# A change to a kernel

A Trainium2 kernel in Tile for eight cores. Each change is traced through the code before it is run; then its result is given, and at the end why.

## The reference

~~~python
import math
import jax, jax.numpy as jnp
from jax import lax
import numpy as np
D_MODEL = 1024
BATCH = 1
SEQ = 1024
DEPTH = 2
N_A = max(1, DEPTH // 2)
N_B = DEPTH - N_A
D_CONV = D_MODEL
CONV_K = 3
N_HEADS = 16
HEAD_DIM = D_MODEL // N_HEADS
D_ATTN = N_HEADS * HEAD_DIM
Q_BLOCK = 128
EPS = 1e-6
kernel_name = "yoco_shortconv_stickbreaking_adaln"
def rmsnorm(x, g):
    xf = x.astype(jnp.float32)
    y = xf * lax.rsqrt(jnp.mean(xf * xf, axis=-1, keepdims=True) + EPS)
    return (y * g.astype(jnp.float32)).astype(x.dtype)
def modulation(c, w, b, n):
    m = jax.nn.silu(c) @ w + b
    return jnp.split(m, n, axis=-1)
def modulated_norm(x, g, shift, scale):
    return rmsnorm(x, g) * (1.0 + scale[:, None, :]) + shift[:, None, :]
def causal_dwconv(u, w):
    return lax.conv_general_dilated(
        u, w[:, None, :].astype(u.dtype), window_strides=(1,),
        padding=[(CONV_K - 1, 0)], dimension_numbers=("NWC", "WIO", "NWC"),
        feature_group_count=u.shape[-1])
def short_conv_layer(x, c, mod_w, mod_b, norm_g, w_in, conv_w, w_out):
    shift, scale, gate = modulation(c, mod_w, mod_b, 3)
    h = modulated_norm(x, norm_g, shift, scale)
    proj = h @ w_in
    b_gate, c_gate, u, z = jnp.split(proj, 4, axis=-1)
    y = b_gate * causal_dwconv(c_gate * u, conv_w)
    y = y * jax.nn.silu(z)
    return x + gate[:, None, :] * (y @ w_out)
def stick_breaking_attention(q, k, v):
    seq = q.shape[2]
    inv_sqrt_d = 1.0 / math.sqrt(q.shape[-1])
    outs = []
    for i in range(seq // Q_BLOCK):
        q0 = i * Q_BLOCK
        kend = q0 + Q_BLOCK
        qb = q[:, :, q0:kend].astype(jnp.float32)
        kb = k[:, :, :kend].astype(jnp.float32)
        vb = v[:, :, :kend]
        z = jnp.einsum('bhqd,bhkd->bhqk', qb, kb) * inv_sqrt_d
        qpos = q0 + jnp.arange(Q_BLOCK)[:, None]
        kpos = jnp.arange(kend)[None, :]
        mask = kpos < qpos
        log_beta = jax.nn.log_sigmoid(z)
        log_1m_beta = jnp.where(mask, log_beta - z, 0.0)
        suffix = lax.cumsum(log_1m_beta, axis=3, reverse=True) - log_1m_beta
        a = jnp.where(mask, jnp.exp(log_beta + suffix), 0.0)
        outs.append(jnp.einsum('bhqk,bhkd->bhqd', a.astype(vb.dtype), vb))
    return jnp.concatenate(outs, axis=2)
def split_heads(t):
    b, s, _ = t.shape
    return t.reshape(b, s, N_HEADS, HEAD_DIM).transpose(0, 2, 1, 3)
def stick_breaking_layer(x, c, k, v, mod_w, mod_b, norm_g, w_qz, w_out):
    shift, scale, gate = modulation(c, mod_w, mod_b, 3)
    h = modulated_norm(x, norm_g, shift, scale)
    proj = h @ w_qz
    q, z = jnp.split(proj, 2, axis=-1)
    o = stick_breaking_attention(split_heads(q), k, v)
    b, _, s, _ = o.shape
    o = o.transpose(0, 2, 1, 3).reshape(b, s, D_ATTN)
    o = o * jax.nn.silu(z)
    return x + gate[:, None, :] * (o @ w_out)
def setup_float32(seed: int = 0) -> dict:
    key = jax.random.key(0)
    ks = jax.random.split(key, 20)
    D = D_MODEL
    nrm = lambda k, shape, s: jax.random.normal(k, shape, jnp.float32) * s
    return {
        "x": nrm(ks[0], (BATCH, SEQ, D), 1.0),
        "c": nrm(ks[1], (BATCH, D), 1.0),
        "a_mod_w": nrm(ks[2], (N_A, D, 3 * D), 0.02),
        "a_mod_b": nrm(ks[3], (N_A, 3 * D), 0.01),
        "a_norm_g": 1.0 + nrm(ks[4], (N_A, D), 0.02),
        "a_w_in": nrm(ks[5], (N_A, D, 4 * D_CONV), D ** -0.5),
        "a_conv_w": nrm(ks[6], (N_A, CONV_K, D_CONV), CONV_K ** -0.5),
        "a_w_out": nrm(ks[7], (N_A, D_CONV, D), D_CONV ** -0.5),
        "kv_mod_w": nrm(ks[8], (D, 2 * D), 0.02),
        "kv_mod_b": nrm(ks[9], (2 * D,), 0.01),
        "kv_norm_g": 1.0 + nrm(ks[10], (D,), 0.02),
        "w_kv": nrm(ks[11], (D, 2 * D_ATTN), D ** -0.5),
        "b_mod_w": nrm(ks[12], (N_B, D, 3 * D), 0.02),
        "b_mod_b": nrm(ks[13], (N_B, 3 * D), 0.01),
        "b_norm_g": 1.0 + nrm(ks[14], (N_B, D), 0.02),
        "b_w_qz": nrm(ks[15], (N_B, D, 2 * D_ATTN), D ** -0.5),
        "b_w_out": nrm(ks[16], (N_B, D_ATTN, D), D_ATTN ** -0.5),
        "final_norm_g": 1.0 + nrm(ks[17], (D,), 0.02),
    }
def reference_float32(x, c, a_mod_w, a_mod_b, a_norm_g, a_w_in, a_conv_w, a_w_out,
              kv_mod_w, kv_mod_b, kv_norm_g, w_kv,
              b_mod_w, b_mod_b, b_norm_g, b_w_qz, b_w_out, final_norm_g):
    k = v = None
    for layer in range(DEPTH):
        if layer < N_A:
            x = short_conv_layer(x, c, a_mod_w[layer], a_mod_b[layer], a_norm_g[layer],
                                 a_w_in[layer], a_conv_w[layer], a_w_out[layer])
        else:
            if layer == N_A:
                kv_shift, kv_scale = modulation(c, kv_mod_w, kv_mod_b, 2)
                hkv = modulated_norm(x, kv_norm_g, kv_shift, kv_scale)
                k_flat, v_flat = jnp.split(hkv @ w_kv, 2, axis=-1)
                k, v = split_heads(k_flat), split_heads(v_flat)
            j = layer - N_A
            x = stick_breaking_layer(x, c, k, v, b_mod_w[j], b_mod_b[j], b_norm_g[j],
                                     b_w_qz[j], b_w_out[j])
    return rmsnorm(x, final_norm_g)
_drawn_inputs = setup_float32
def setup_float32(seed=0):
    import zlib
    import numpy as np
    out = dict(_drawn_inputs(seed))
    spreads = {}
    factors = {'a_mod_b': 3.91,
     'a_norm_g': 3.72,
     'kv_mod_b': 8.0,
     'kv_norm_g': 8.0,
     'b_mod_b': 8.0,
     'b_norm_g': 8.0,
     'final_norm_g': 2.885}
    for name, (base, spread) in spreads.items():
        noise = np.random.default_rng([zlib.crc32(name.encode()), seed]).standard_normal(out[name].shape)
        drawn = base * np.exp(spread * noise) if base else spread * noise
        out[name] = __import__('jax').numpy.asarray(drawn.astype(out[name].dtype))
    for name, factor in factors.items():
        out[name] = (out[name] * factor).astype(out[name].dtype)
    return out
def setup_inputs():
    return {k: jnp.asarray(v).astype(jnp.bfloat16) for k, v in setup_float32(0).items()}
def reference(**inputs):
    out = reference_float32(**{k: v.astype(jnp.float32) for k, v in inputs.items()})
    return jax.tree.map(lambda v: v.astype(jnp.bfloat16), out)
~~~

## The kernel

This version passes the check below. Parts that the changes do not touch are left out, as marked.

~~~python
from concourse import mybir, bass
AF = mybir.ActivationFunctionType
OP = mybir.AluOpType
AX = mybir.AxisListType
bf = mybir.dt.bfloat16
f16 = mybir.dt.float16
f32 = mybir.dt.float32
RG = [list(range(8))]
EPS = 1e-6
def input_shard_spec():
    ax = ("core_a", "core_b", "hbm")
    return {
# ... lines 13 to 19 left out
def kernel(tc, ins, outs):
    nc = tc.nc
    ins = {k: t[tuple(slice(None) for _ in t.shape)] for k, t in ins.items()}
    PS = bass.MemoryType.PSUM
    with (
        tc.tile_pool(name="sb", bufs=1) as sb,
        tc.tile_pool(name="wk", bufs=2) as wk,
        tc.tile_pool(name="pbig", bufs=2, space=PS) as pbig,
        tc.tile_pool(name="pt", bufs=2, space=PS) as pt,
        tc.tile_pool(name="pm", bufs=1, space=PS) as pmm,
        tc.manual_schedule(),
    ):
        x = ins["x"][0]
        out = outs[0][0]
        queue = []
        def bulk(dst, src, depth=3):
            d = nc.sync.dma_start(out=dst, in_=src)
            if len(queue) >= depth:
                tc.add_manual_dep(
                    d.ins, queue[-depth].ins.name,
                    mybir.DependencyInfo(mybir.DependencyClass.Sync, mybir.DependencyReason.DATA),
                    reason="bounds the transfers in flight",
                )
            queue.append(d)
            return d
# ... lines 45 to 56 left out
        nc.scalar.dma_start(out=vecs[0:8, :], in_=rows8(ins["c"][0]))
        bmoda = sb.tile([1, 384], bf, name="bmoda")
        nc.scalar.dma_start(out=bmoda[:], in_=ins["a_mod_b"])
        nc.scalar.dma_start(out=vecs[8:16, :], in_=rows8(ins["a_norm_g"][0]))
        wam = sb.tile([128, 8, 384], bf, name="wam", tag="s6")
        amw = kxn(ins["a_mod_w"][0])
        for k0, k1 in ((0, 3), (3, 6), (6, 8)):
            bulk(wam[:, k0:k1], amw[:, k0:k1])
# ... lines 65 to 67 left out
        xtt = sb.tile([128, 4, 1024], bf, name="xtt", tag="s8x")
        xh = sb.tile([4, 1024], bf, name="xh")
        def load_x(s, j):
            bulk(xtt[:, 2 * s + j, :], x[bass.ds(hh * 256 + (512 * s + 128 * j), 128), :])
        wins = [sb.tile([128, 8, 2, 256], bf, name=f"win{i}", tag=("s8a", "s8b")[i]) for i in range(2)]
        winv = ins["a_w_in"][0].rearrange("(a p) (g c) -> p a g c", p=128, g=4)
        def load_win(i, j):
            src = (2, 1, 3, 0)[2 * i + j]
            for k0 in (0, 4):
                bulk(wins[i][:, k0:k0 + 4, j], winv[:, k0:k0 + 4, src, bass.ds(g4 * 256, 256)])
        load_x(0, 0)
        load_x(0, 1)
        load_win(0, 0)
        load_win(0, 1)
        load_x(1, 0)
        load_x(1, 1)
        nc.sync.dma_start(out=xh[0:2, :], in_=x[bass.ds(hh * 254, 2), :])
        nc.sync.dma_start(out=xh[2:4, :], in_=x[bass.ds(hh * 256 + 510, 2), :])
        cwr = sb.tile([3, 256], bf, name="cwr")
        nc.sync.dma_start(out=cwr[:], in_=ins["a_conv_w"][0][:, bass.ds(g4 * 256, 256)])
        load_win(1, 0)
        load_win(1, 1)
        wkm = sb.tile([128, 8, 640], bf, name="wkm")
        kmw = kxn(ins["kv_mod_w"])
        bmw = kxn(ins["b_mod_w"][0])
        nc.sync.dma_start(out=vecs2[0:8, :], in_=rows8(ins["kv_norm_g"]))
        nc.sync.dma_start(out=vecs2[8:16, :], in_=rows8(ins["b_norm_g"][0]))
        bmodb = sb.tile([1, 640], bf, name="bmodb")
        nc.sync.dma_start(out=bmodb[:, 0:256], in_=ins["kv_mod_b"].unsqueeze(0))
        nc.sync.dma_start(out=bmodb[:, 256:640], in_=ins["b_mod_b"])
        for k0 in (0, 4):
            bulk(wkm[:, k0:k0 + 4, 0:256], kmw[:, k0:k0 + 4])
        for k0, k1 in ((0, 3), (3, 6), (6, 8)):
            bulk(wkm[:, k0:k1, 256:640], bmw[:, k0:k1])
# ... lines 102 to 108 stand in the diff
                bulk(wao[:, k0:k0 + 4, o * 256:(o + 1) * 256], aow[:, k0:k0 + 4, o * 256:(o + 1) * 256])
        wp = sb.tile([128, 8, 4, 128], bf, name="wp")
        wqv = ins["b_w_qz"][0].rearrange("(a p) (g c) -> p a g c", p=128, g=2)
        wkv = ins["w_kv"].rearrange("(a p) (g c) -> p a g c", p=128, g=2)
        for g in (2, 0, 3, 1):
# ... lines 114 to 121 stand in the diff
                out=gfin[c * 32:(c + 1) * 32, :],
                in_=ins["final_norm_g"][c * 256:(c + 1) * 256].unsqueeze(0).broadcast_to([32, 256]),
            )
        ident = sb.tile([128, 128], bf, name="ident")
        nc.gpsimd.memset(ident[:], 0.0)
        nc.gpsimd.affine_select(
            out=ident[:], in_=ident[:], compare_op=OP.not_equal, fill=1.0, base=0,
            pattern=[[-1, 128]], channel_multiplier=1,
        )
        identh = sb.tile([128, 128], f16, name="identh")
        nc.gpsimd.tensor_copy(identh[:], ident[:])
        mneg = sb.tile([128, 128], bf, name="mneg")
        nc.gpsimd.memset(mneg[:], 0.0)
        nc.gpsimd.affine_select(
            out=mneg[:], in_=mneg[:], compare_op=OP.is_ge, fill=-1e30, base=-1,
            pattern=[[-1, 128]], channel_multiplier=1,
        )
        mhalf = sb.tile([128, 1], f32, name="mhalf")
        nc.gpsimd.memset(mhalf[:], -0.5)
        ones = sb.tile([128, 128], f32, name="ones")
        nc.gpsimd.memset(ones[:], 1.0)
        onesq = sb.tile([128, 128], bf, name="onesq")
        nc.gpsimd.memset(onesq[:], 1.0)
        onesb = sb.tile([128, 2], bf, name="onesb")
        nc.gpsimd.memset(onesb[:, 0:1], 1.0)
        nc.gpsimd.memset(onesb[:, 1:2], 0.0)
        zero1 = sb.tile([128, 1], f32, name="zero1")
        nc.gpsimd.memset(zero1[:], 0.0)
        quad = sb.tile([128, 4, 32], f32, name="quad")
        nc.gpsimd.tensor_tensor(quad[:, 0], ident[:, 0:32], ident[:, 32:64], OP.add)
        nc.gpsimd.tensor_tensor(quad[:, 1], ident[:, 64:96], ident[:, 96:128], OP.add)
        nc.gpsimd.tensor_tensor(quad[:, 0], quad[:, 0], quad[:, 1], OP.add)
        for c in range(1, 4):
            nc.gpsimd.tensor_copy(quad[:, c], quad[:, 0])
        def keep_warm(n):
            ps = pmm.tile([128, 512], f32, name="mm")
            for _ in range(n):
                nc.tensor.matmul(ps[:], ident[:], idle[:], start=True, stop=True)
# ... lines 160 to 162 left out
        def rstd_of(ssq, n, name):
            ms = wk.tile([n, 1], f32, name=f"ms{name}")
            nc.vector.tensor_scalar(ms[:], ssq, 1.0 / 1024, EPS, op0=OP.mult, op1=OP.add)
            r = wk.tile([n, 1], f32, name=f"r{name}")
            nc.gpsimd.tensor_tensor(r[:], ms[:], mhalf[0:n, :], OP.pow)
            return r
        def hilo(src, shape, name):
            hl = sb.tile([*shape, 2], bf, name=name)
            nc.vector.tensor_copy(hl[..., 0], src)
            nc.vector.tensor_tensor(hl[..., 1], src, hl[..., 0], OP.subtract)
            return hl
        def interleave(*gens):
            gens = list(gens)
            while gens:
                gens = [g for g in gens if next(g, g) is not g]
        def exchange(dst, src, **kw):
            with tc.collective(replica_groups=RG, shared_outs=[dst], sems=1, **kw) as cc:
                (recv,) = cc.sems
                inc = cc.remote_dma_broadcast_einops(dst, src, remote_sem=recv, rearrange="R p S f -> S p R f")
                cc.wait_inc(recv, inc, acquire=[dst])
        def opened(dst, **kw):
            cm = tc.collective(replica_groups=RG, shared_outs=[dst], sems=1, **kw)
            cc = cm.__enter__()
            def send(src, **pattern):
                (recv,) = cc.sems
                inc = cc.remote_dma_broadcast_einops(dst, src, remote_sem=recv, **pattern)
                cc.wait_inc(recv, inc, acquire=[dst])
                cm.__exit__(None, None, None)
            return send
        GATHER = dict(repeat="R p f -> S p R f")
        SCATTER = dict(rearrange="R p S f -> S p R f")
        def gather(dst, src, **kw):
            with tc.collective(replica_groups=RG, shared_outs=[dst], sems=1, **kw) as cc:
                (recv,) = cc.sems
                inc = cc.remote_dma_broadcast_einops(dst, src, remote_sem=recv, repeat="R p f -> S p R f")
                cc.wait_inc(recv, inc, acquire=[dst])
        vc = sb.tile([128, 38], f32, name="vc")
        fl = sb.tile([128, 1], f32, name="fl")
        nc.vector.tensor_copy(fl[:], flags[:, bass.ds(vid, 1)])
        keep_warm(5)
        pv = pt.tile([128, 64], bf, name="t")
        nc.tensor.transpose(pv[:, 0:8], vecs[0:8, :], ident[0:8, 0:8])
        sc = sb.tile([128, 8], f32, name="sc")
        nc.scalar.activation(sc[:], pv[:, 0:8], AF.Silu)
        sc2 = hilo(sc[:], [128, 8], "sc2")
        keep_warm(3)
        def modulate(w, nblk, bias, name, **kw):
            every = sb.tile([128, 8, nblk], f32, name=name + "_all")
            send = opened(every[:], **kw)
            ps = pt.tile([128, nblk, 2], f32, name="t")
            for j in range(nblk):
                for k in range(8):
                    nc.tensor.matmul(ps[:, j, :], w[:, k, j * 128:(j + 1) * 128], sc2[:, k, :], start=(k == 0), stop=False)
                nc.tensor.matmul(
                    ps[:, j, :], bias[0:1, j * 128:(j + 1) * 128], onesb[0:1, :], start=False, stop=True
                )
            m = sb.tile([128, nblk], f32, name=name)
            nc.vector.tensor_reduce(m[:], ps[:], axis=AX.X, op=OP.add)
            send(m[:], **GATHER)
            return every
        moda = modulate(wam, 3, bmoda, "moda")[:].rearrange("p r j -> p (r j)")
# ... lines 224 to 230 stand in the diff
            nc.scalar.activation(junk[:], rows, AF.Square, accum_out=ssq[:])
            r = wk.tile([n, 1], f32, name="rx")
            nc.gpsimd.tensor_scalar(r[:], ssq[:], 1024 * EPS, None, op0=OP.add)
            nc.gpsimd.tensor_tensor(r[:], r[:], mhalf[0:n, :], OP.pow)
            xn = wk.tile([n, 1024], bf, name="xn")
            nc.vector.tensor_scalar(xn[:], rows, r[:], 32.0, op0=OP.mult, op1=OP.mult)
            return xn
        def modulated(dst, src, k):
            if k < 4:
                nc.scalar.activation(dst, src, AF.Identity, scale=gsa[:, k:k + 1], bias=sha[:, k:k + 1])
            else:
                nc.vector.tensor_scalar(dst, src, gsa[:, k:k + 1], sha[:, k:k + 1], op0=OP.mult, op1=OP.add)
        def transposed_x(p, xn):
            for k in range(8):
                nc.tensor.transpose(p[:, k], xn[:, k * 128:(k + 1) * 128], ident[:])
        xoT = sb.tile([128, 8, 128], bf, name="xoT")
        cwd = sb.tile([128, 6, 128], bf, name="cwd")
        cu = sb.tile([128, 2, 2, 258], bf, name="cu")
        x1T = [sb.tile([128, 8, 64], f32, name=f"x1T{h}") for h in range(2)]
        yrs = [sb.tile([128, 8, 2, 32], bf, name=f"yr{h}") for h in range(2)]
        x1hl = []
        xall = [sb.tile([128, 8, 8, 64], bf, name=f"xall{h}") for h in range(2)]
        def proj_a(ps, i, js, s):
            for cb in range(2):
                for n, k in enumerate((4, 0, 5, 1, 6, 2, 7, 3)):
                    for j in js:
                        nc.tensor.matmul(
                            ps[:, j, cb * 256:cb * 256 + 256], wins[i][:, k, j, cb * 128:cb * 128 + 128],
                            hT[:, k, 4 + s * 256:260 + s * 256], start=(n == 0), stop=(n == 7),
                        )
        def halo():
            ph = pmm.tile([128, 2, 2, 4], f32, name="po")
            for j in range(2):
                for cb in range(2):
                    for k in range(8):
                        nc.tensor.matmul(
                            ph[:, j, cb, :], wins[0][:, k, j, cb * 128:cb * 128 + 128], hT[:, k, 0:4],
# ... lines 268 to 272 left out
            nc.vector.tensor_tensor(ch[:], ph[:, 1], uh[:], OP.mult)
            nc.vector.tensor_scalar(cu[:, 0, :, 0:2], ch[:, :, 0:2], fl[:], None, op0=OP.mult)
            nc.vector.tensor_copy(cu[:, 1, :, 0:2], ch[:, :, 2:4])
        def conv(s, sz):
            pc = pmm.tile([128, 512], f32, name=("mm", "po")[s])
# ... lines 278 to 282 left out
            csz = wk.tile([128, 512], f32, name="csz")
            nc.vector.tensor_tensor(csz[:], pc[:], sz[:], OP.mult)
            return csz
        def gated_c(s, p1):
            u = wk.tile([128, 512], f32, name="u")
            nc.scalar.copy(u[:], p1[:, 0])
            nc.vector.tensor_tensor(
                cu[:, s, :, 2:258], p1[:, 1].rearrange("p (a b) -> p a b", a=2), u[:].rearrange("p (a b) -> p a b", a=2), OP.mult
            )
        def silu_z(p2):
            sz = wk.tile([128, 512], f32, name="sz")
            nc.scalar.activation(sz[:], p2[:, 0], AF.Silu)
            return sz
        def send_y(s, p2, csz, send):
            y = wk.tile([128, 8, 2, 32], bf, name="y", tag="k1")
            nc.vector.tensor_tensor(
                y[:], p2[:, 1].rearrange("p (c S t) -> p S c t", c=2, S=8), csz[:].rearrange("p (c S t) -> p S c t", c=2, S=8), OP.mult
            )
            send(y[:].rearrange("p r c t -> p r (c t)"), **SCATTER)
        def open_y(s):
            return opened(yrs[s][:].rearrange("p r c t -> p r (c t)"), stream=f"y{s}")
        def out_a(px, s, half):
            yr = yrs[s]
            for o in range(4):
                for k in range(8):
                    nc.tensor.matmul(
                        px[:, o, :], wao[:, k, (half * 4 + o) * 128:(half * 4 + o + 1) * 128],
                        yr[:].rearrange("p (a g) c t -> p g c a t", a=2)[:, k // 2, k % 2], start=(k == 0), stop=(k == 7)
                    )
        sqs = [sb.tile([128, 8, 64], bf, name=f"sq{s}") for s in range(2)]
        def residual(px, s, half):
            o = slice(half * 4, half * 4 + 4)
            x1 = x1T[s]
            nc.vector.tensor_tensor(x1[:, o], px[:], gatea[:, o].unsqueeze(2).broadcast_to([128, 4, 64]), OP.mult)
            nc.vector.tensor_tensor(x1[:, o], x1[:, o], xoT[:, o, s * 64:(s + 1) * 64], OP.add)
            nc.scalar.activation(sqs[s][:, o], x1[:, o], AF.Square)
        def rstd_1(s):
            pss = pbig.tile([64, 1], f32, name="big")
            for k in range(8):
                nc.tensor.matmul(pss[:], sqs[s][:, k, :], onesb[:, 0:1], start=(k == 0), stop=(k == 7))
            return rstd_of(pss[:], 64, "1")
        def spread(r):
            dg = wk.tile([64, 64], f32, name="dg")
            nc.vector.tensor_scalar(dg[:], ident[0:64, 0:64], r[:], None, op0=OP.mult)
# ... lines 327 to 335 stand in the diff
        keep_warm(5)
        p0a = pt.tile([128, 4, 256], bf, name="t")
        p0b = pt.tile([128, 4, 256], bf, name="t")
        xn0 = normed(xtt[:, 0, :], 128)
        xn1 = normed(xtt[:, 1, :], 128)
        pv2 = pmm.tile([128, 64], bf, name="po")
        nc.tensor.transpose(pv2[:, 0:16], vecs[0:16, :], ident[0:16, 0:16])
        nc.vector.tensor_copy(vc[:, 8:16], pv2[:, 8:16])
        for j, xn in ((0, xn0), (1, xn1)):
            for k in (4, 0, 5, 1, 6, 2, 7, 3):
                p = p0a if k < 4 else p0b
                nc.tensor.transpose(p[:, k % 4, j * 128:j * 128 + 128], xn[:, k * 128:(k + 1) * 128], ident[:])
        keep_warm(3)
        nc.vector.scalar_tensor_tensor(gsa[:], moda[:, 8:16], 1.0, vc[:, 8:16], OP.add, OP.mult)
        for k in range(8):
            modulated(hT[:, k, 4:260], (p0a if k < 4 else p0b)[:, k % 4, :], k)
        xn2 = normed(xtt[:, 2, :], 128)
        xn3 = normed(xtt[:, 3, :], 128)
        xnh = normed(xh[:], 4)
        p1 = pbig.tile([128, 2, 512], f32, name="big")
        proj_a(p1, 0, (0, 1), 0)
        gated_c(0, p1)
        p2 = pt.tile([128, 8, 128], bf, name="t")
        transposed_x(p2, xn2)
        p3 = pt.tile([128, 8, 128], bf, name="t")
        transposed_x(p3, xn3)
        ph = pmm.tile([128, 8, 4], bf, name="po")
        for k in range(8):
            nc.tensor.transpose(ph[:, k, :], xnh[:, k * 128:(k + 1) * 128], ident[0:4, 0:4])
        hh1 = sb.tile([128, 8, 4], f32, name="hh1")
        nc.vector.tensor_tensor(hh1[:], ph[:], gsa[:].unsqueeze(2).broadcast_to([128, 8, 4]), OP.mult)
        nc.vector.tensor_tensor(hT[:, :, 0:4], hh1[:], sha.unsqueeze(2).broadcast_to([128, 8, 4]), OP.add)
        pv3 = pmm.tile([128, 64], bf, name="mm")
        for cb in range(2):
            nc.tensor.transpose(pv3[:, cb * 4:cb * 4 + 3], cwr[:, cb * 128:(cb + 1) * 128], ident[0:3, 0:3])
        nc.vector.tensor_copy(vc[:, 32:38].rearrange("p (j c) -> p c j", c=2), pv3[:, 0:8].rearrange("p (c j) -> p c j", c=2)[:, :, 0:3])
        pz = pbig.tile([128, 2, 512], f32, name="big")
        proj_a(pz, 1, (0,), 0)
        for j, p in ((0, p2), (1, p3)):
            for k in range(8):
                dst, src = hT[:, k, 260 + 128 * j:388 + 128 * j], p[:, k, :]
                if j == 0:
                    nc.scalar.activation(dst, src, AF.Identity, scale=gsa[:, k:k + 1], bias=sha[:, k:k + 1])
                else:
                    nc.vector.tensor_scalar(dst, src, gsa[:, k:k + 1], sha[:, k:k + 1], op0=OP.mult, op1=OP.add)
        for j in range(6):
            nc.vector.tensor_scalar(cwd[:, j], ident[:], vc[:, 32 + j:33 + j], None, op0=OP.mult)
# ... lines 383 to 385 left out
        proj_a(pz, 1, (1,), 0)
        csz = conv(0, sz0)
        send_y(0, pz, csz, sy)
        p1 = pbig.tile([128, 2, 512], f32, name="big")
        proj_a(p1, 0, (0, 1), 1)
        gated_c(1, p1)
        mod2 = modulate(wkm, 5, bmodb, "mod2", stream="mod2")
        mkv = sb.tile([128, 16], f32, name="mkv")
        mb = sb.tile([128, 24], f32, name="mb")
        gsk = sb.tile([128, 8], f32, name="gsk")
        gsb = sb.tile([128, 8], f32, name="gsb")
        pz = pbig.tile([128, 2, 512], f32, name="big")
        proj_a(pz, 1, (0,), 1)
        sz1 = silu_z(pz)
        po = pt.tile([128, 8, 128], bf, name="t")
        for k in range(8):
            nc.tensor.transpose(po[:, k, :], xo[:, k * 128:(k + 1) * 128], ident[:])
        nc.scalar.copy(xoT[:], po[:])
        pv4 = pt.tile([128, 64], bf, name="t")
        nc.tensor.transpose(pv4[:, 0:16], vecs2[:], ident[0:16, 0:16])
        nc.vector.tensor_copy(vc[:, 16:32], pv4[:, 0:16])
        csz = conv(1, sz1)
        sy = open_y(1)
        proj_a(pz, 1, (1,), 1)
        nc.vector.tensor_copy(mkv[:].rearrange("p (r j) -> p r j", j=2), mod2[:, :, 0:2])
        nc.vector.tensor_copy(mb[:].rearrange("p (r j) -> p r j", j=3), mod2[:, :, 2:5])
        nc.vector.scalar_tensor_tensor(gsk[:], mkv[:, 8:16], 1.0, vc[:, 16:24], OP.add, OP.mult)
        nc.vector.scalar_tensor_tensor(gsb[:], mb[:, 8:16], 1.0, vc[:, 24:32], OP.add, OP.mult)
# ... lines 414 to 562 stand in the diff
                    nc.tensor.matmul(
                        ps[c * 32:c * 32 + 32, :], gr[:, k, :], wbo[:, k, c * 256:c * 256 + 256], start=(k == 0), stop=False,
                        tile_position=(0, c * 32),
                    )
            for j in range(2):
                for q in range(2):
                    for c in range(4):
                        nc.tensor.matmul(
                            ps[c * 32:c * 32 + 32, j * 128:(j + 1) * 128], x1hl[s][:, c * 2 + j, a * 32:a * 32 + 32, q], ident[:],
                            start=False, stop=(j == 1 and q == 1), tile_position=(0, c * 32),
                        )
            junk = wk.tile([128, 256], bf, name="junk2", tag="junk")
            ssq = wk.tile([128, 1], f32, name="ssqf")
            nc.scalar.activation(junk[:], ps[:], AF.Square, accum_out=ssq[:])
            yield
            pss = pt.tile([128, 1], f32, name="t")
            nc.tensor.matmul(pss[:], quad[:].rearrange("p a b -> p (a b)"), ssq[:], start=True, stop=True)
            r = rstd_of(pss[:], 128, "f")
# ... lines 581 to 627 stand in the diff
~~~

## The check

Each version is built for the chip and then run in the instruction-level simulator with its race detector on. The run must end, and the outputs must be finite and agree with the reference within bounds. A version can fail by a data race, a semaphore race, a deadlock, NaN or inf, wrong values, a read of memory that it has not written, or a refusal by the build. The simulator fills memory that was never written with NaN and refuses most reads of bytes that still belong to an earlier tile. Tile gives a tile its slot at its first write; tiles of one tag take their slots in the order in which the code first writes them, while other ready work may be reordered; a deadlock over slots is found when the kernel is built.

## Change 1, to the kernel above

~~~diff
--- before.py
+++ after.py
@@ -102,7 +102,7 @@
         xo = sb.tile([128, 1024], bf, name="xo")
         for s in range(4):
             nc.sync.dma_start(out=xo[32 * s:32 * s + 32, :], in_=x[bass.ds(pid * 32 + 256 * s, 32), :])
-        wao = sb.tile([128, 8, 1024], bf, name="wao")
+        wao = sb.tile([128, 8, 1024], bf, name="wao", tag="s16")
         aow = kxn(ins["a_w_out"][0])
         for o in range(4):
             for k0 in (0, 4):
@@ -114,8 +114,6 @@
             v = wqv[:, :, g] if g < 2 else wkv[:, :, g - 2]
             bulk(wp[:, :, g], v[:, :, bass.ds(pid * 128, 128)])
         wbo = sb.tile([128, 8, 1024], bf, name="wbo")
-        for k in range(8):
-            bulk(wbo[:, k], ins["b_w_out"][0][k * 128:(k + 1) * 128, :])
         gfin = sb.tile([128, 256], bf, name="gfin")
         for c in range(4):
             nc.sync.dma_start(
@@ -224,7 +222,7 @@
         gsa = sb.tile([128, 8], f32, name="gsa")
         sha = moda[:, 0:8]
         gatea = moda[:, 16:24]
-        hT = sb.tile([128, 8, 516], bf, name="hT")
+        hT = sb.tile([128, 8, 516], bf, name="hT", tag="s8h")
         def normed(rows, n):
             junk = wk.tile([n, 1024], bf, name="junk")
             ssq = wk.tile([n, 1], f32, name="ssqx")
@@ -327,9 +325,10 @@
             prb = pbig.tile([128, 64], f32, name="big")
             nc.tensor.matmul(prb[:], ones[0:64, :], dg[:], start=True, stop=True)
             return prb
+        last_xn1 = [None]
         def send_x(s, prb, send):
             xn1 = wk.tile([128, 8, 64], bf, name="xn1", tag="k1")
-            nc.vector.tensor_tensor(xn1[:], x1T[s][:], prb[:].unsqueeze(1).broadcast_to([128, 8, 64]), OP.mult)
+            last_xn1[0] = nc.vector.tensor_tensor(xn1[:], x1T[s][:], prb[:].unsqueeze(1).broadcast_to([128, 8, 64]), OP.mult)
             send(xn1[:].rearrange("p k t -> p (k t)"), **GATHER)
         def open_x(s):
             return opened(xall[s][:].rearrange("p r k t -> p r (k t)"), stream=f"x{s}")
@@ -414,149 +413,175 @@
         send_y(1, pz, csz, sy)
         nc.scalar.activation(warm0[:], warm0[:], AF.Sigmoid)
         wpf = sb.tile([128, 4, 8, 128], bf, name="wpf")
-        folds = [(g, k) for g in (2, 0, 3, 1) for k in range(8)]
-        def fold_p(n):
-            for _ in range(min(n, len(folds))):
-                g, k = folds.pop(0)
-                nc.vector.tensor_scalar(wpf[:, g, k], wp[:, k, g], (gsb if g < 2 else gsk)[:, k:k + 1], None, op0=OP.mult)
+        def fold_p(eng, g, k0, k1):
+            for k in range(k0, k1):
+                scale = (gsb if g < 2 else gsk)[:, k:k + 1]
+                if eng is nc.scalar:
+                    eng.mul(wpf[:, g, k], wp[:, k, g], scale)
+                else:
+                    eng.tensor_scalar(wpf[:, g, k], wp[:, k, g], scale, None, op0=OP.mult)
         dgk = sb.tile([128, 8, 128], bf, name="dgk")
         for k in range(8):
-            nc.vector.tensor_scalar(dgk[:, k], ident[:], mb[:, 16 + k:17 + k], None, op0=OP.mult)
-        shk = hilo(mkv[:, 0:8], [128, 8], "shk")
-        shb = hilo(mb[:, 0:8], [128, 8], "shb")
+            nc.scalar.mul(dgk[:, k], ident[:], mb[:, 16 + k:17 + k])
+        grow = sb.tile([128, 1024], bf, name="grow")
         sx = open_x(0)
         px = [[pmm.tile([128, 4, 64], f32, name=n) for n in ("mm", "po")], [pt.tile([128, 4, 64], f32, name="t") for _ in range(2)]]
         out_a(px[0][0], 0, 0)
         residual(px[0][0], 0, 0)
+        fold_p(nc.gpsimd, 3, 0, 8)
+        fold_p(nc.scalar, 2, 0, 2)
         out_a(px[0][1], 0, 1)
         residual(px[0][1], 0, 1)
-        fold_p(4)
-        out_a(px[1][0], 1, 0)
-        r0 = rstd_1(0)
-        residual(px[1][0], 1, 0)
-        out_a(px[1][1], 1, 1)
-        prb0 = spread(r0)
-        residual(px[1][1], 1, 1)
-        send_x(0, prb0, sx)
-        sx = open_x(1)
-        keep_warm(2)
-        r1 = rstd_1(1)
-        fold_p(3)
-        prb1 = spread(r1)
-        fold_p(3)
-        send_x(1, prb1, sx)
         pg = pbig.tile([128, 8, 128], f32, name="big")
         for k in range(8):
             nc.tensor.matmul(pg[:, k, :], onesq[:], dgk[:, k], start=True, stop=True)
-        grow = sb.tile([128, 1024], bf, name="grow")
-        nc.scalar.copy(grow[:], pg[:].rearrange("p a b -> p (a b)"))
-        keep_warm(3)
+        r0 = rstd_1(0)
+        shk = hilo(mkv[:, 0:8], [128, 8], "shk")
+        shb = hilo(mb[:, 0:8], [128, 8], "shb")
+        nc.scalar.copy(grow[:, 0:512], pg[:, 0:4].rearrange("p a b -> p (a b)"))
+        nc.scalar.copy(grow[:, 512:1024], pg[:, 4:8].rearrange("p a b -> p (a b)"))
+        fold_p(nc.gpsimd, 1, 0, 4)
+        out_a(px[1][0], 1, 0)
+        prb0 = spread(r0)
+        send_x(0, prb0, sx)
+        sx = open_x(1)
+        residual(px[1][0], 1, 0)
+        fold_p(nc.scalar, 2, 2, 6)
+        out_a(px[1][1], 1, 1)
+        residual(px[1][1], 1, 1)
+        keep_warm(2)
+        r1 = rstd_1(1)
+        fold_p(nc.scalar, 2, 6, 8)
+        fold_p(nc.vector, 0, 0, 4)
         pb2 = pbig.tile([128, 4, 2], f32, name="big")
         b2 = sb.tile([128, 4], f32, name="b2")
         for g in (2, 0, 3, 1):
             for k in range(8):
                 nc.tensor.matmul(pb2[:, g, :], wp[:, k, g, :], (shb if g < 2 else shk)[:, k, :], start=(k == 0), stop=(k == 7))
-        fold_p(6)
+        prb1 = spread(r1)
+        send_x(1, prb1, sx)
+        for k in range(8):
+            d = nc.sync.dma_start(out=wbo[:, k], in_=ins["b_w_out"][0][k * 128:(k + 1) * 128, :])
+            tc.add_manual_dep(
+                d.ins, last_xn1[0].ins.name,
+                mybir.DependencyInfo(mybir.DependencyClass.Sync, mybir.DependencyReason.DATA),
+                reason="keeps the exchange first",
+            )
+        fold_p(nc.scalar, 0, 4, 8)
+        fold_p(nc.gpsimd, 1, 4, 8)
         nc.vector.tensor_reduce(b2[:], pb2[:], axis=AX.X, op=OP.add)
-        fold_p(16)
-        keep_warm(10)
+        keep_warm(2)
+        nfold = [0]
+        def fold(eng, n):
+            for _ in range(n):
+                if nfold[0] < 16:
+                    k, c = nfold[0] // 2, nfold[0] % 2
+                    nfold[0] += 1
+                    w = wbo[:, k, c * 512:(c + 1) * 512]
+                    eng.tensor_tensor(w, w, grow[:, c * 512:(c + 1) * 512], OP.mult)
         for s in range(2):
             x1hl.append(hilo(x1T[s][:], [128, 8, 64], f"x1hl{s}"))
-        def fold(n):
-            k, c = n // 2, n % 2
-            nc.gpsimd.tensor_tensor(
-                wbo[:, k, c * 512:(c + 1) * 512], wbo[:, k, c * 512:(c + 1) * 512], grow[:, c * 512:(c + 1) * 512], OP.mult
-            )
-        for n in range(10):
-            fold(n)
         qkv = sb.tile([128, 2, 1024], bf, name="qkv")
         qT, kT = qkv[:, 0, :], qkv[:, 1, :]
         vT = sb.tile([128, 1025], f16, name="vT")
-        nc.vector.memset(vT[:, 0:1], 0.0)
+        nc.gpsimd.memset(vT[:, 0:1], 0.0)
         dvT = sb.tile([128, 1024], f16, name="dvT")
         dv = sb.tile([128, 8, 128], f16, name="dv")
         zs = sb.tile([128, 1024], f32, name="zs")
         def project(ps, h, g):
             cols = slice(h * 512, h * 512 + 512)
             for k in range(8):
+                if k == 4:
+                    yield
                 rhs = xall[h][:, :, k, :].rearrange("p r (a t) -> p a r t", a=2)
-                nc.tensor.matmul(ps, wpf[:, g, k, :], rhs, start=(k == 0), stop=(k == 7))
+                nc.tensor.matmul(ps[:], wpf[:, g, k, :], rhs, start=(k == 0), stop=(k == 7))
             bias = b2[:, g:g + 1]
             if g == 0:
-                nc.scalar.activation(qT[:, cols], ps, AF.Identity, bias=bias)
+                nc.scalar.activation(qT[:, cols], ps[:], AF.Identity, bias=bias)
             elif g == 2:
-                nc.scalar.activation(kT[:, cols], ps, AF.Identity, bias=bias)
+                nc.scalar.activation(kT[:, cols], ps[:], AF.Identity, bias=bias)
             elif g == 3:
                 c0 = h * 512
-                nc.scalar.activation(vT[:, c0 + 1:c0 + 513], ps, AF.Identity, bias=bias)
-                nc.vector.tensor_tensor(dvT[:, cols], vT[:, c0:c0 + 512], vT[:, c0 + 1:c0 + 513], OP.subtract)
+                nc.scalar.activation(vT[:, c0 + 1:c0 + 513], ps[:], AF.Identity, bias=bias)
+                nc.gpsimd.tensor_tensor(dvT[:, cols], vT[:, c0:c0 + 512], vT[:, c0 + 1:c0 + 513], OP.subtract)
             else:
                 sgz = wk.tile([128, 512], f32, name="sgz", tag="u")
-                nc.scalar.activation(sgz[:], ps, AF.Sigmoid, bias=bias)
-                nc.vector.scalar_tensor_tensor(zs[:, cols], ps, bias, sgz[:], OP.add, OP.mult)
+                nc.scalar.activation(sgz[:], ps[:], AF.Sigmoid, bias=bias)
+                nc.vector.scalar_tensor_tensor(zs[:, cols], ps[:], bias, sgz[:], OP.add, OP.mult)
         def turn_v(h):
             c0 = h * 512
             p = pt.tile([128, 4, 128], f16, name="t")
             for j in range(4):
                 nc.tensor.transpose(p[:, j, :], dvT[:, c0 + j * 128:c0 + (j + 1) * 128], identh[:])
             nc.scalar.copy(dv[:, h * 4:h * 4 + 4, :], p[:])
-        NP = 5
         sbuf = [sb.tile([128, 2, 1024], f32, name=f"sbuf{i}", tag=("s8a", "s8b")[i]) for i in range(2)]
-        Pt = sb.tile([128, NP, 1024], f16, name="Pt", tag="s8x")
+        Pt = sb.tile([128, 3, 2, 1024], f16, name="Pt", tag="s8x")
+        aTb = sb.tile([128, 2, 2, 8, 128], f16, name="aTb", tag="s8h")
+        falls = sb.tile([128, 4, 8, 256], bf, name="falls", tag="s16")
         gTs = [sb.tile([128, 8, 32], bf, name=f"gT{h}") for h in range(4)]
-        pos = {}
-        units = [(i, e) for i in (0, 1, 2, 3, 7, 6, 5, 4) for e in range(2)]
-        def weigh(n0):
-            i, e = units[n0]
+        grs = [sb.tile([128, 8, 32], bf, name=f"gr{h}") for h in range(4)]
+        ORDER = (3, 2, 1, 7, 6, 5, 4, 0)
+        def weigh(i):
+            u = ORDER.index(i)
             n = 128 * (i + 1)
-            rows = slice(e * 64, e * 64 + 64)
-            z = pbig.tile([128, 1024], f32, name="big")
+            zt = [pbig.tile([128, 1024], f32, name="big") for _ in range(2)]
             for c0 in range(0, n, 512):
                 c1 = min(n, c0 + 512)
                 last = c1 == n
-                nc.tensor.matmul(z[:, c0:c1], qT[rows, i * 128:(i + 1) * 128], kT[rows, c0:c1], start=True, stop=not last)
+                for e in range(2):
+                    rows = slice(e * 64, e * 64 + 64)
+                    nc.tensor.matmul(zt[e][:, c0:c1], qT[rows, i * 128:(i + 1) * 128], kT[rows, c0:c1], start=True, stop=not last)
                 if last:
-                    nc.tensor.matmul(z[:, n - 128:n], ident[:], mneg[:], start=False, stop=True)
-            s = sbuf[(n0 // 2) % 2][:, n0 % 2, :]
-            nc.scalar.activation(s[:, 0:n], z[:, 0:n], AF.Sigmoid, scale=-0.125)
-            P = Pt[:, n0 % NP, :]
-            nc.vector.tensor_tensor_scan(
-                P[:, 0:n][:, ::-1], s[:, 0:n][:, ::-1], zero1[:].broadcast_to([128, n]), 1.0, OP.mult, OP.add
+                    for e in range(2):
+                        nc.tensor.matmul(zt[e][:, n - 128:n], ident[:], mneg[:], start=False, stop=True)
+            for e in range(2):
+                s = sbuf[u % 2][:, e, :]
+                P = Pt[:, u % 3, e, :]
+                nc.scalar.activation(s[:, 0:n], zt[e][:, 0:n], AF.Sigmoid, scale=-0.125)
+                nc.vector.tensor_tensor_scan(
+                    P[:, 0:n][:, ::-1], s[:, 0:n][:, ::-1], zero1[:].broadcast_to([128, n]), 1.0, OP.mult, OP.add
+                )
+                nc.gpsimd.affine_select(
+                    out=P[:, n - 128:n], in_=P[:, n - 128:n], compare_op=OP.is_ge, fill=0.0, base=-1,
+                    pattern=[[-1, 128]], channel_multiplier=1,
+                )
+        def turn(i):
+            u = ORDER.index(i)
+            for e in range(2):
+                P = Pt[:, u % 3, e, :]
+                p = pt.tile([128, 8, 128], f16, name="t")
+                for j in range(i + 1):
+                    nc.tensor.transpose(p[:, j, :], P[:, j * 128:(j + 1) * 128], identh[:])
+                nc.scalar.copy(aTb[:, u % 2, e, 0:i + 1, :], p[:, 0:i + 1, :])
+        def apply(i):
+            u = ORDER.index(i)
+            po = pmm.tile([128, 128], f32, name="po")
+            nc.tensor.matmul(po[:], identh[:], vT[:, i * 128:(i + 1) * 128], start=True, stop=False)
+            for j in range(i + 1):
+                for e in range(2):
+                    rows = slice(e * 64, e * 64 + 64)
+                    nc.tensor.matmul(po[rows, :], dv[:, j, rows], aTb[:, u % 2, e, j, :], start=False, stop=(j == i))
+            S0 = (i % 2) * 4
+            nc.vector.tensor_tensor(
+                gTs[i // 2][:, S0:S0 + 4, :], po[:].rearrange("p (S t) -> p S t", t=32),
+                zs[:, i * 128:(i + 1) * 128].rearrange("p (S t) -> p S t", t=32), OP.mult,
             )
-            nc.gpsimd.affine_select(
-                out=P[:, n - 128:n], in_=P[:, n - 128:n], compare_op=OP.is_ge, fill=0.0, base=-1,
-                pattern=[[-1, 128]], channel_multiplier=1,
-            )
-        def turn(n0):
-            i, e = units[n0]
-            P = Pt[:, n0 % NP, :]
-            p = pt.tile([128, 8, 128], f16, name="t")
-            for j in range(i + 1):
-                nc.tensor.transpose(p[:, j, :], P[:, j * 128:(j + 1) * 128], identh[:])
-            aT = wk.tile([128, 8, 128], f16, name="aT")
-            nc.scalar.copy(aT[:, 0:i + 1, :], p[:, 0:i + 1, :])
-            return aT
-        def apply(n0, aT):
-            i, e = units[n0]
-            rows = slice(e * 64, e * 64 + 64)
-            if e == 0:
-                pos[i] = pmm.tile([128, 128], f32, name="po")
-                nc.tensor.matmul(pos[i][:], identh[:], vT[:, i * 128:(i + 1) * 128], start=True, stop=False)
-            po = pos[i]
-            for j in range(i + 1):
-                nc.tensor.matmul(po[rows, :], dv[:, j, rows], aT[:, j, :], start=False, stop=(j == i))
-            if e == 1:
-                S0 = (i % 2) * 4
-                nc.vector.tensor_tensor(
-                    gTs[i // 2][:, S0:S0 + 4, :], po[:].rearrange("p (S t) -> p S t", t=32),
-                    zs[:, i * 128:(i + 1) * 128].rearrange("p (S t) -> p S t", t=32), OP.mult,
-                )
-        grs = [sb.tile([128, 8, 32], bf, name=f"gr{h}") for h in range(4)]
+        sequence = [("g", 1), ("g", 3), ("f", 1), ("g", 2), ("f", 3), ("g", 0), ("f", 2), ("f", 0)]
+        current = []
+        def open_next():
+            if sequence:
+                kind, n = sequence.pop(0)
+                dst = grs[n][:] if kind == "g" else falls[:, n]
+                current[:] = [(kind, n), opened(dst, stream=f"o{kind}{n}")]
+        def send_piece(kind, n, src, **pattern):
+            assert current[0] == (kind, n)
+            current[1](src, **pattern)
+            open_next()
+        open_next()
         def finish(n):
             s, a = n // 2, n % 2
             gr = grs[n]
-            fall = wk.tile([128, 8, 256], bf, name="fall")
-            send = opened(fall[:], stream="f3") if n == 2 else None
+            fall = falls[:, n]
             ps = pmm.tile([128, 256], f32, name="mm")
             for k in range(8):
                 for c in range(4):
@@ -581,47 +606,45 @@
             yield
             fin = wk.tile([128, 256], bf, name="fin")
             nc.vector.scalar_tensor_tensor(fin[:], ps[:], r[:], gfin[:], OP.mult, OP.mult)
-            if send is None:
-                send = opened(fall[:])
-            send(fin[:], **GATHER)
+            send_piece("f", n, fin[:], **GATHER)
             ov = out.rearrange("(n r t) f -> n t r f", n=4, r=8)
             for c in range(4):
-                (nc.scalar if n == 2 and c % 2 else nc.sync).dma_start(
+                (nc.scalar if n == 0 and c % 2 else nc.sync).dma_start(
                     out=ov[n, :, :, c * 256:(c + 1) * 256], in_=fall[c * 32:c * 32 + 32],
                 )
-        order = (2, 0, 3, 1)
-        aTs = {}
-        done = {}
-        nfold = [10]
-        def step(op, n):
+        parts = {}
+        def step(op, arg):
             if op == "P":
-                i = order.index(n)
-                ps = (pmm, pt)[i // 2].tile([128, 512], f32, name=("mm", "po", "t", "t")[i])
-                project(ps[:], 0, n)
-            elif op == "Q":
-                ps = pmm.tile([128, 512], f32, name="mm")
-                project(ps[:], 1, n)
-            elif op == "V":
+                h, g = int(arg[0]), int(arg[1])
+                if arg not in parts:
+                    pool, name = {"02": (pmm, "mm"), "00": (pmm, "po"), "12": (pt, "t"), "10": (pt, "t"), "03": (pmm, "mm"), "13": (pmm, "po")}.get(arg, (pmm, "mm"))
+                    ps = pool.tile([128, 512], f32, name=name)
+                    parts[arg] = project(ps, h, g)
+                next(parts[arg], None)
+                return
+            n = int(arg)
+            if op == "V":
                 turn_v(n)
             elif op == "W":
                 weigh(n)
-                if n >= 2 and nfold[0] < 16:
-                    fold(nfold[0])
-                    nfold[0] += 1
             elif op == "T":
-                aTs[n] = turn(n)
+                turn(n)
             elif op == "A":
-                apply(n, aTs.pop(n))
+                apply(n)
             elif op == "X":
-                exchange(grs[n][:], gTs[n][:], stream=f"g{n % 2}")
+                send_piece("g", n, gTs[n][:], **SCATTER)
             elif op == "F":
-                if n not in done:
-                    done[n] = finish(n)
-                next(done[n], None)
+                if n not in parts:
+                    parts[n] = finish(n)
+                next(parts[n], None)
             elif op == "K":
                 keep_warm(n)
-        plan = """P2 P0 P3 W0 W1 P1 W2 W3 V0 T0 T1 A0 W4 T2 A1 W5 Q2 T3 A2 W6 T4 A3 X0 W7 Q0 T5 A4 T6 A5 W8 Q3 T7 A6 W9 A7 X1
-            V1 W10 Q1 T8 W11 T9 A8 F0 T10 A9 W12 F0 T11 A10 W13 F0 T12 A11 X3 F1 W14 T13 A12 F1 W15 T14 A13 F1 F3 T15 A14
-            F3 A15 X2 F3 K5 F2 F2 F2"""
+            elif op == "G":
+                fold(nc.gpsimd, n)
+            elif op == "D":
+                fold(nc.vector, n)
+        plan = """P02 P02 P00 P00 D4 P12 W3 P12 P10 W2 P10 T3 W1 W7 G1 P03 P03 G2 T2 W6 P01 P01 G2 V0 A3 T1 G3 P13 P13
+            A2 X1 W5 G2 P11 P11 V1 A1 T7 G2 A7 W4 T6 A6 X3 F1 W0 T5 F1 A5 F1 F3 T4 F3 A4 X2 T0 F3 A0 X0 F2 F2 F2 K3
+            F0 F0 F0"""
         for st in plan.split():
-            step(st[0], int(st[1:]))
+            step(st[0], st[1:])
~~~

### Trace

1. Hunks in order.
- `wao` gets tag "s16". The eight `wbo` loads leave the `bulk` queue. `hT` gets tag "s8h".
- `send_x` records its multiply in `last_xn1`.
- `fold_p` takes an engine and a range. `dgk` moves to `nc.scalar.mul`. The `out_a`/`residual`/`rstd_1`/`spread`/`send_x` sequence is reordered, and `pg` moves up.
- `wbo` loads follow `send_x(1)` with a manual dependency. `fold` gains a counter.
- `project` becomes a generator. `Pt` is `[128,3,2,1024]`, `aTb` (tag "s8h") replaces `aT`, and `falls` (tag "s16") replaces `fall`.
- `weigh`/`turn`/`apply` take both heads. `ORDER` replaces `units`.
- Exchanges go through `open_next`/`send_piece`, and the plan is new.

2. Space. `wao` is 8*1024*2 = 16384 bytes and `falls` is 4*8*256*2 = 16384. `hT` is 8256 and `aTb` is 2*2*8*128*2 = 8192. `Pt` grows from 10240 to 12288 in "s8x". The `wk` pool loses `fall` (2*4096) and `aT` (2*2048). The total falls by about 10 KiB.

3. Do the shared tags block? `wao` is last read by `out_a(px[1][1], 1, 1)`. `falls` is first opened as ("f",1) after X3, much later. `hT` is last read by `proj_a(pz, 1, (1,), 1)`, and `aTb` is first written at T3. Each earlier tile has no reader after the later one's first write, so neither slot can cycle.

4. PSUM "big", two slots. First writes in PE order are pg, pss0, prb0, pss1, pb2, prb1.
- prb0 needs the two `grow` copies if it takes pg's slot. These are on ScalarE behind `residual(px[0][1])`, folds of group 2 and `dgk`, none of which needs prb0.
- pss1 needs `rstd_of` of pss0. pb2 needs the multiply of `send_x(0)`, issued on VectorE before `residual(px[1][0])`. prb1 needs pss1 read.
- The first `zt` pair needs the `b2` reduce and the multiply of `send_x(1)`. Both come earlier in the code.

No wait points forward. Tags "mm" and "po" carry px[0], then `keep_warm`, then projections, and "t" carries px[1], all read before reuse.

5. Folded weights. Group 3: GpSimd 0..8. Group 2: ScalarE 0..2, 2..6, 6..8. Group 1: GpSimd 0..4, 4..8. Group 0: VectorE 0..4, ScalarE 4..8. All 32 blocks are written before the plan starts, and each block has one writer. Operands are SBUF, so GpSimd never touches PSUM, which the Trainium skill's PSUM page forbids. `nc.scalar.mul` with a `[128,1]` scale is an ACTIVATE scale; the skill's ScalarE page allows per-partition pointer scales.

6. `wbo`. Each load waits on `last_xn1[0].ins.name`, set by `send_x(1)` just before. VectorE issues that multiply before D4's folds, which wait for the loads, so there is no cycle. Folds by the plan: D4, G1, G2, G2, G3, G2, G2 = 16, exactly 8 rows times 2 halves, and the last G2 stands before A7, ahead of F1. No half is left unfolded and none is folded twice. `grow` is written in halves 0:512 and 512:1024 before any of them.

7. Projections. A name's first visit runs k = 0..3 and its second k = 4..7 plus the bias step. Every P name occurs twice: P02, P00, P12, P10, P03, P01, P13, P11. Does the split disturb an accumulation? Between the halves of P12 stands W3, which writes "big" banks only; between those of P10 stands W2, likewise. Different banks, so no `first_mm` clears the open group's bits.

8. Readiness of operands. W3 reads q 384:512 and k 0:512: P00 and P02 are done. W7 reads q 896:1024 and k 0:1024: P12 and P10 are done. V0 follows P03, while P13 reads `vT[:, 512]` from P03. A3 follows P01 (`zs`) and V0. A7 follows P13, P11 and V1. `vT[:, 0:1]` is zeroed by GpSimd beforehand, so P03's subtraction reads written bytes.

9. Rotations. ORDER is 3,2,1,7,6,5,4,0 and W, T follow it.
- `Pt` slot u%3: W7 (u=3) after T3; W6 (u=4) after T2; W5 after T1; W4 after T7; W0 (u=7) after T6.
- `aTb` slot u%2: T1 (u=2) after A3; T7 (u=3) after A2; T6 after A1; T5 after A7; T4 after A6; T0 (u=7) after A5.

Every overwrite follows its last reader in the code, so the tracked order is the right data order.

10. `weigh` and `apply`. The two heads use row halves 0–63 and 64–127. The skill's PSUM page forbids different row tiles in one bank at once; `zt[0]` and `zt[1]` are separate tiles, so the banks differ. For i=7, chunk 512:1024 is the last and takes `mneg` in columns 896:1024. For i=0, n=128 and the one chunk takes it. In `apply`, one `start=True` covers 128 partitions, then halves add with K=128. Those are column tiles, in disjoint quadrants, and the final j closes both.

11. Exchanges. Opened order: g1, g3, f1, g2, f3, g0, f2, f0. Sends by the plan: X1, X3, third F1, X2, third F3, X0, third F2, third F0. In `finish`, two yields give three visits. F3's first two visits precede X2 and do not send; its third follows X2. The assertion `current[0] == (kind, n)` holds each time. X1 follows A3 and A2; X3 follows A7, A6; X2 follows A5, A4; X0 follows A1, A0. Every core runs the same order, so no pair waits crosswise.

12. Could a remote write land in `falls` while `wao` is read, or in a piece being stored? The open of f1 follows all `wao` reads and takes the slot by `shared_outs`. Pieces `falls[:, n]` are disjoint, and each is sent once. `grs` and `gTs` are four separate tiles each. The eight new stream names use resources that the printed lines do not count; no conflict is visible.

13. `finish` keeps `ps` in "mm" over three visits. Between F1's visits stand W0, T5 and A5; between F3's stand T4, A4, X2 and T0. None writes "mm". K3 stands after F2 ends. The `pss` tile in "t" waits only for ScalarE copies already issued.

14. Forecast: no fault was met. The riskiest new access is the remote write into `falls` over `wao`'s bytes, closed by `opened(dst, ...)` with `shared_outs=[dst]`, placed after every `out_a`. What remains uncertain is the builder's limit on streams and its treatment of slices of one shared tile. A pass is expected.

Verdict before the run: it passes the check (chance of passing: 77 in 100).

### Result

The version passed the check.

## Why change 1 passed

A near version gave wrong values:

~~~text
AssertionError: relative error 1.840313e-01 > 2e-2
assert 0.18403126073697204 < 0.02
~~~

From that version to this one:

~~~diff
--- before.py
+++ after.py
@@ -644,5 +644,5 @@
             elif op == "D":
                 fold(nc.vector, n)
-        plan = """P02 P02 P00 P00 D4 P12 W3 P12 P10 W2 P10 T3 W1 W7 G1 P03 P03 G2 T2 W6 P01 P01 G2 V0 A3 T1 G2 P13 P13
+        plan = """P02 P02 P00 P00 D4 P12 W3 P12 P10 W2 P10 T3 W1 W7 G1 P03 P03 G2 T2 W6 P01 P01 G2 V0 A3 T1 G3 P13 P13
             A2 X1 W5 G2 P11 P11 V1 A1 T7 G2 A7 W4 T6 A6 X3 F1 W0 T5 F1 A5 F1 F3 T4 F3 A4 X2 T0 F3 A0 X0 F2 F2 F2 K3
             F0 F0 F0"""
~~~

The place that breaks most easily is the scaling of `wbo` by `grow`. The change replaces a self-completing scheme (ten folds up front, then one per `W` from `W2` until 16) with a counter that the plan text alone must run to 16.

`fold` takes `k, c = nfold[0] // 2, nfold[0] % 2` in each of its `n` passes and multiplies one 512-column half of one `wbo[:, k]`. With eight k and two halves, 16 passes are needed. The guard `if nfold[0] < 16` stops extra passes but supplies no missing ones. The passing plan gives 4+1+2+2+3+2+2 = 16, and its last `G2` precedes the first `F1`, where `finish` reads `wbo`.

The near version has `G2` where the passing plan has `G3`, so it makes 15 passes, numbers 0 to 14. Number 15 never runs: `wbo[:, 7, 512:1024]` stays as loaded, without its gate. It is written, finite and ordered, so no memory or race check trips. The message is only `relative error 1.840313e-01 > 2e-2`. It names no tile, but this token is the only difference between the two versions.

The deciding rule comes from the code: every half must be folded exactly once before `finish` reads it. The other risks close too: `ORDER` slots are rewritten only after their last readers, and sends follow `sequence`.

The trace in hindsight. The forecast was right. Step 6 decided it: it summed the plan's folds to 16, "exactly 8 rows times 2 halves", and placed the last `G2` before `F1`. That is the count the near version misses by one. The recount agrees for the space figures, the "big" order, the slot reuse and the exchange order. Step 12 left the eight stream names open because the printed lines do not count such resources; the result shows that the build accepts them and the sharing of `falls` by slices. It settles nothing about the chip.

To carry over. When a change hands a fixed number of in-place updates to counts in a plan string, add the counts up against the number of pieces and check that the last comes before the first reader; a guard against overrun does not catch a shortfall.
